# A change to a kernel

A Trainium2 kernel in raw Bass. Each change is traced through the code before it is run; then its result is given, and at the end why.

## The inputs

From the reference program:

~~~python
D_MODEL = 1024
BATCH = 1
SEQ = 512
DEPTH = 2
HEAD_DIM = 64
D_MIX = D_MODEL
D_FF = 2816
PLE_DIM = 256
ROPE_THETA = 10000.0
LN_EPS = 1e-5
RMS_EPS = 1e-6
NEG_INF = -1e30
LOG_FLOOR = 1e-30
ATTN_QBLK = 128
NSA_WIDTH = D_MIX // 4
NSA_HEADS = NSA_WIDTH // HEAD_DIM
NSA_KV = 1
CMP_LEN = 32
CMP_STRIDE = 16
CMP_HID = 256
SEL_BLOCK = 64
SEL_TOPN = 16
SEL_FORCE = 1e4
NSA_WINDOW = 512
NSA_QBLK = SEL_BLOCK
SWA_WIDTH = D_MIX // 4
SWA_HEADS = SWA_WIDTH // HEAD_DIM
SWA_KV = 2
SWA_WINDOW = 128
HGRN_WIDTH = D_MIX // 2
HGRN_HEADS = 4
HGRN_DIM = HGRN_WIDTH // HGRN_HEADS
HGRN_CHUNK = 64
N_IN = (NSA_WIDTH + 6 * NSA_KV * HEAD_DIM + 3 * NSA_HEADS
        + SWA_WIDTH + 2 * SWA_KV * HEAD_DIM + 4 * HGRN_WIDTH)
kernel_name = 'hybrid_nsa_swa_hgrn2_macaron_deepnorm'
_drawn_inputs = setup_inputs
def setup_inputs(seed: int = 0) -> dict:
    key = jax.random.key(seed)
    ks = jax.random.split(key, 20)
    f32 = jnp.float32
    beta = (8.0 * DEPTH) ** -0.25
    def nrm(k, shape, scale):
        return jax.random.normal(k, shape, f32) * scale
    return {
        'x': nrm(ks[0], (BATCH, SEQ, D_MODEL), 1.0),
        'p': nrm(ks[1], (DEPTH, BATCH, SEQ, PLE_DIM), 1.0),
        'ln_g': 1.0 + nrm(ks[2], (DEPTH, 3, D_MODEL), 0.02),
        'ln_b': nrm(ks[3], (DEPTH, 3, D_MODEL), 0.02),
        'ffn_w_gu': nrm(ks[4], (DEPTH, 2, D_MODEL, 2 * D_FF), D_MODEL ** -0.5),
        'ffn_w_down': nrm(ks[5], (DEPTH, 2, D_FF, D_MODEL), beta * D_FF ** -0.5),
        'w_in': nrm(ks[6], (DEPTH, D_MODEL, N_IN), D_MODEL ** -0.5),
        'w_out': nrm(ks[7], (DEPTH, D_MIX, D_MODEL), beta * D_MIX ** -0.5),
        'cmp_pos': nrm(ks[8], (DEPTH, CMP_LEN, HEAD_DIM), 0.1),
        'cmp_k_w1': nrm(ks[9], (DEPTH, CMP_LEN * HEAD_DIM, CMP_HID), (CMP_LEN * HEAD_DIM) ** -0.5),
        'cmp_k_w2': nrm(ks[10], (DEPTH, CMP_HID, HEAD_DIM), CMP_HID ** -0.5),
        'cmp_v_w1': nrm(ks[11], (DEPTH, CMP_LEN * HEAD_DIM, CMP_HID), (CMP_LEN * HEAD_DIM) ** -0.5),
        'cmp_v_w2': nrm(ks[12], (DEPTH, CMP_HID, HEAD_DIM), CMP_HID ** -0.5),
        'swa_sinks': nrm(ks[13], (DEPTH, SWA_HEADS), 0.5),
        'hgrn_lb_raw': nrm(ks[14], (DEPTH, HGRN_WIDTH), 0.1),
        'hgrn_norm_g': 1.0 + nrm(ks[15], (DEPTH, HGRN_WIDTH), 0.02),
        'ple_w': nrm(ks[16], (DEPTH, PLE_DIM, D_MODEL), beta * PLE_DIM ** -0.5),
        'ple_gate_w': nrm(ks[17], (DEPTH, D_MODEL, D_MODEL), D_MODEL ** -0.5),
        'ple_gate_b': nrm(ks[18], (DEPTH, D_MODEL), 0.02),
    }
def setup_inputs(seed=0):
    import zlib
    import numpy as np
    out = dict(_drawn_inputs(seed))
    spreads = {}
    factors = {'cmp_pos': 7.947,
     'cmp_k_w1': 4.628,
     'cmp_k_w2': 4.836,
     'swa_sinks': 8.0,
     'hgrn_lb_raw': 4.548,
     'hgrn_norm_g': 8.0,
     'ple_gate_b': 8.0}
    for name, (base, spread) in spreads.items():
        noise = np.random.default_rng([zlib.crc32(name.encode()), seed]).standard_normal(out[name].shape)
        drawn = base * np.exp(spread * noise) if base else spread * noise
        out[name] = __import__('jax').numpy.asarray(drawn.astype(out[name].dtype))
    for name, factor in factors.items():
        out[name] = (out[name] * factor).astype(out[name].dtype)
    return out
~~~

## The kernel

This version passes the check below. Parts that the changes do not touch are left out, as marked.

~~~python
from contextlib import ExitStack
import numpy as np
import concourse.bass as bass
from concourse import mybir
F32 = mybir.dt.float32
F32R = mybir.dt.float32r
ALU = mybir.AluOpType
ACT = mybir.ActivationFunctionType
AX = mybir.AxisListType
P = 128
D_MODEL, SEQ, DEPTH, D_FF, PLE_DIM = 1024, 512, 2, 2816, 256
HEAD_DIM, NSA_HEADS, SWA_HEADS, HGRN_HEADS = 64, 4, 4, 4
CMP_LEN, CMP_STRIDE, CMP_HID = 32, 16, 256
N_CMP = (SEQ - CMP_LEN) // CMP_STRIDE + 1
DT = D_MODEL // P
FT = D_FF // P
QT = SEQ // P
# ... lines 18 to 24 left out
LN_FLOOR = float(np.log(np.float32(1e-30)))
RAW, SPLIT = 3, 4
SBUF_BEGIN, SBUF_END = 16512, 229344
LEVELS = 7
T_Q, T_CMP, T_KK, T_VV, T_GATE, T_SQ, T_SK, T_SV, T_HQ, T_HF, T_HI, T_HG = 0, 2, 3, 4, 5, 6, 8, 9, 10, 14, 18, 22
C_ID, C_ROT, C_DUP, C_ROTDUP, C_BAND, C_CAUSAL, C_CMP = (P * k for k in range(7))
# ... lines 31 to 66 left out
def build(nc, x, p, ln_g, ln_b, ffn_w_gu, ffn_w_down, w_in, w_out, cmp_pos, cmp_k_w1, cmp_k_w2, cmp_v_w1,
          cmp_v_w2, swa_sinks, hgrn_lb_raw, hgrn_norm_g, ple_w, ple_gate_w, ple_gate_b, consts_d, rope_d, out):
    with ExitStack() as whole:
# ... lines 70 to 75 left out
        ps = whole.enter_context(nc.psum_tensor("banks", [P, 8, 512], F32))
        low = [SBUF_BEGIN]
        ident = place(low, "ident", [P, P])
        mean_w = place(low, "mean_w", [P, P])
# ... lines 80 to 89 left out
        STAGE_END = high[0]
        xhi = place(high, "xhi", [P, DT, SEQ], F32R)
        xT = place(high, "xT", [P, DT, SEQ])
        par = place(high, "par", [P, P])
        xsum = place(high, "xsum", [P, SEQ])
# ... lines 95 to 101 stand in the diff
                "misc_in": 16 * 4, "aux_in": 16 * 3, "rope_in": 16 * 2, "made": 4, "out_act": 15, "out_dve": 11,
                "a0": 4, "d0": 4, "a1": 4, "d1": 4, "d2": 4, "p2": 4, "lev_exp": 8, "a2": 4, "d3": 4, "c_mm": 16, "att_done": 16,
                "b4_mm": 17, "b4_out": 17, "st_mm": 12, "st_out": 12, "pv_done": 16, "o_raw": 4, "sq_done": 4, "ms_mm": 4,
                "ms_out": 4, "rs_act": 4, "o_done": 4, "pos_turned": 1, "pos_out": 1, "blk_zero": 1, "blk_done": 2,
                "rope_mm": 6, "rope_step": 6, "rope_out": 6, "swapped": 4,
# ... lines 107 to 111 left out
        sems = {name: nc.alloc_semaphore(name) for name in SIZE}
# ... lines 113 to 116 left out
        def upto(name, i, n):
            size = SIZE[name]
            if isinstance(size, int):
                return sems[name], size * i + n
            return sems[name], (i // len(size)) * sum(size) + sum(size[:i % len(size)]) + n
# ... lines 122 to 129 left out
        def add(src, kt, n=P, split=True, cmp=None):
# ... lines 131 to 194 left out
        def split_hi(act, n):
            if n >= TOTAL:
                return
            c = split_at[n]
            act.wait_ge(raw_in[c % RAW], arrived(c))
            if n >= SPLIT:
                act.wait_ge(sems["mm_done"], n - SPLIT + 1)
            act.activation(part_view(whi, n), raw_view(c).rearrange("p k n -> p (k n)"), ACT.Copy).then_inc(sems["hi_done"], 1)
        def split_lo(dve, n):
            if n >= TOTAL:
                return
            dve.wait_ge(sems["hi_done"], n + 1)
            dve.tensor_tensor(part_view(wlo, n), raw_view(split_at[n]).rearrange("p k n -> p (k n)"), part_view(whi, n),
                              ALU.subtract).then_inc(sems["lo_done"], 1)
        def ahead(s):
            return (4, 5) if s == 3 else (6, 7) if s == 4 else (s + 3,)
        def three(pe, bank, w_hi, w_lo, x_hi, x_lo, first, last):
            pe.matmul(bank, w_hi, x_hi, start=first, stop=False)
            pe.matmul(bank, w_hi, x_lo, start=False, stop=False)
            return pe.matmul(bank, w_lo, x_hi, start=False, stop=last)
        def multiply(pe, n, bank, hi, lo, first=True, last=True, ks=None, ready=None, finish=True):
# ... lines 216 to 219 left out
            for i, k in enumerate(ks):
                if ready:
                    ready(k)
                mm = three(pe, ps[:, bank, :], whi[:, slot, k, :], wlo[:, slot, k, :], hi(k), lo(k),
                           first and i == 0, last and i == len(ks) - 1)
            if finish:
                mm.then_inc(sems["mm_done"], 1)
        def multiply_first(pe, n, banks, version):
            for u in range(3):
                pe.wait_ge(sems["lo_done"], n + u + 1)
            for k in range(DT + 1):
# ... lines 231 to 236 left out
                if k:
                    pe.wait_ge(*upto("x_lo", version, k))
                    for u in range(3):
                        slot = (n + u) % SPLIT
                        mm = pe.matmul(ps[:, banks[u], :], whi[:, slot, k - 1, :], xlo[:, k - 1, :], start=False, stop=(k == DT))
                        if k == DT:
                            mm.then_inc(sems["mm_done"], 1)
# ... lines 244 to 259 stand in the diff
                pe.matmul(ps[:, 3, 0:C_HG - C_MASK], ident_r[:], mask_r[:], start=True, stop=True)
        def norm_act(act, i, version, between):
            layer, which = i // 3, i % 3
            act.wait_ge(*upto("mean_mm", i, 1))
            act.activation(shift[:], ps[:, 6, :], ACT.Square).then_inc(sems["d2_out"], 1)
            act.wait_ge(*upto("v_out", i, 1))
            then(act, "act", act.activation(shift[:], xsum[:], ACT.Ln))
            act.activation(shift[:], shift[:], ACT.Exp, scale=-0.5).then_inc(sems["r_out"], 1)
            for j in range(DT):
# ... lines 269 to 271 left out
                act.activation(xhi[:, j, :], xT[:, j, :], ACT.Identity, bias=b, scale=g).then_inc(sems["x_hi"], 1)
                act.activation(xT[:, j, :], xT[:, j, :], ACT.Identity, bias=b, scale=g).then_inc(sems["affine"], 1)
                if j == 4:
                    between()
        def x_low(dve, i, version, j):
            dve.wait_ge(*upto("affine", i, j + 1))
            dve.wait_ge(*upto("x_hi", version, j + 1))
            dve.tensor_tensor(xlo[:, j, :], xT[:, j, :], xhi[:, j, :], ALU.subtract).then_inc(sems["x_lo"], 1)
        def norm_dve(dve, i, version, eps, between=None):
            t, r = xsum[:], shift[:]
# ... lines 282 to 285 left out
            def take_mean(j):
                return dve.tensor_tensor(xT[:, j, :], xT[:, j, :], ps[:, 6, :], ALU.subtract)
# ... lines 288 to 290 left out
            dve.scalar_tensor_tensor(out=t, in0=ps[:, 7, :], scalar=eps, in1=r, op0=ALU.add, op1=ALU.subtract).then_inc(sems["v_out"], 1)
            centred = [count(take_mean(0)), count(take_mean(1))]
            dve.wait_ge(*upto("r_out", i, 1))
            then(dve, "dve", dve.tensor_tensor(t, t, r, ALU.mult))
            then(dve, "dve", dve.scalar_tensor_tensor(out=t, in0=t, scalar=-0.5, in1=r, op0=ALU.mult, op1=ALU.mult))
            then(dve, "dve", dve.scalar_tensor_tensor(out=t, in0=t, scalar=1.5, in1=r, op0=ALU.add, op1=ALU.mult))
            for j in range(DT):
                if j > 1:
                    dve.wait_ge(sems["dve_step"], centred[j])
                dve.tensor_tensor(xT[:, j, :], xT[:, j, :], t, ALU.mult).then_inc(sems["scaled"], 1)
# ... lines 301 to 321 left out
        def ffn_pe(pe, layer, half):
# ... lines 323 to 329 left out
            for j in range(DT):
                for part, (k0, kt) in enumerate(DOWN):
                    if part == 0 and j >= 2:
                        pe.wait_ge(*(upto("y_raw", i, j - 1) if j < 4 else upto("y_ok", i, j - 1)))
# ... lines 334 to 339 left out
                    if (j, part) == (2, 0):
                        m0_pe(pe, i, 2)
                    if (j, part) == (3, 0) and half:
                        pe.wait_ge(*upto("p_in", layer, 16 * QT))
                        for k in range(PT_):
                            for t in range(QT):
                                mm = pe.transpose(ps[:, 2 + k, t * P:(t + 1) * P], pin[:, t, k * P:(k + 1) * P], ident[:])
                            mm.then_inc(sems["p_turned"], 1)
                    if (j, part) == (DT - 1, 1):
                        pe.wait_ge(*upto("acc", i, DT - 2))
                        pe.matmul(ps[:, 6, :], mean_w[:], xsum[:], start=True, stop=False)
                        pe.wait_ge(*upto("sq_used", i, DT - 1))
                        pe.matmul(ps[:, 7, :], mean_w[:], sqsum[:], start=True, stop=False)
            if half:
                embed_pe(pe, layer, 0, (0,))
            pe.wait_ge(*upto("y_ok", i, DT))
            pe.matmul(ps[:, 6, :], mean_w[:], xT[:, DT - 1, :], start=False, stop=True).then_inc(sems["mean_mm"], 1)
            pe.wait_ge(*upto("squared", i, DT))
            pe.matmul(ps[:, 7, :], mean_w[:], sq_f[(DT - 1) % 2], start=False, stop=True).then_inc(sems["sq_mm"], 1)
# ... lines 359 to 364 left out
                act.wait_ge(sems["mm_done"], n0 + 2 * q + 1)
# ... lines 366 to 402 left out
        def ffn_dve(dve, layer, half):
            f, i, version, n0 = ffn_of(layer, half)
            def product(q):
                dve.wait_ge(*upto("gate_done", f, q + 1))
                dve.wait_ge(sems["mm_done"], n0 + 2 * q + 2)
                if q >= 2:
                    dve.wait_ge(*upto("h_lo", f, q - 1))
                dve.tensor_tensor(prod[:, q % 2, :], gate[:, q % 2, :], ps[:, 2 * (q % 2) + 1, :], ALU.mult).then_inc(sems["h_done"], 1)
            def hidden_lo(q):
                dve.wait_ge(*upto("h_hi", f, q + 1))
                dve.tensor_tensor(hlo[:, q, :], prod[:, q % 2, :], hhi[:, q, :], ALU.subtract).then_inc(sems["h_lo"], 1)
            def evict(j):
                dve.wait_ge(sems["mm_done"], n0 + UP + 3 * j + 3)
                if j < 2:
                    dve.scalar_tensor_tensor(out=xT[:, j, :], in0=xT[:, j, :], scalar=2.0 * ALPHA, in1=ps[:, 4 + j % 2, :],
                                             op0=ALU.mult, op1=ALU.add).then_inc(sems["y_raw"], 1)
                else:
                    dve.tensor_tensor(xT[:, j, :], xT[:, j, :], ps[:, 4 + j % 2, :], ALU.add).then_inc(sems["y_ok"], 1)
            for s in range(3, UP + 3 * DT):
# ... lines 422 to 435 left out
                if (j, part) == (2, 2):
                    shift_dve(dve, i, 2)
                    for k in range(2):
                        dve.tensor_tensor(xT[:, k, :], xT[:, k, :], shift[:], ALU.subtract).then_inc(sems["y_ok"], 1)
# ... lines 440 to 443 left out
                if half and (j, part) == (5, 1):
                    for k in range(PT_):
                        dve.wait_ge(*upto("p_hi", layer, k + 1))
                        dve.tensor_tensor(plo[:, k, :], ps[:, 2 + k, :], phi[:, k, :], ALU.subtract).then_inc(sems["p_lo"], 1)
# ... lines 448 to 451 left out
        def ffn_pool(pool, layer, half):
            i = ffn_of(layer, half)[1]
            for j in range(1, DT - 1):
                pool.wait_ge(*upto("y_ok", i, j + 1))
                if j > 1:
                    pool.wait_ge(*upto("acc", i, j - 1))
                pool.tensor_tensor(xsum[:], xT[:, 0, :] if j == 1 else xsum[:], xT[:, j, :], ALU.add).then_inc(sems["acc"], 1)
                pool.wait_ge(*upto("squared", i, j + 1))
                if j > 1:
                    pool.wait_ge(*upto("sq_used", i, j))
                pool.tensor_tensor(sqsum[:], sq_f[0] if j == 1 else sqsum[:], sq_f[j % 2], ALU.add).then_inc(sems["sq_used"], 2 if j == 1 else 1)
# ... lines 463 to 470 left out
        E_BANK, G_BANK = (0, 1, 2, 6, 7, 0, 4, 5), (3, 4, 5, 1, 2, 3, 6, 7)
        def embed_pe(pe, layer, at_, tiles):
# ... lines 473 to 477 left out
            for j in tiles:
# ... lines 479 to 481 left out
                for k in range(PT_):
                    mm = three(pe, ps[:, E_BANK[j], :], hi[:, k, m * P:(m + 1) * P], lo[:, k, m * P:(m + 1) * P],
                               phi[:, k, :], plo[:, k, :], k == 0, k == PT_ - 1)
            if tiles[-1] == whole_[-1]:
                mm.then_inc(sems["mm_done"], 1)
        def turn_out(pe, layer, tiles):
            for j in tiles:
# ... lines 489 to 491 left out
                for t in range(QT):
                    mm = pe.transpose(ps[:, j % 4, t * P:(t + 1) * P], xT[:, j, t * P:(t + 1) * P], ident[:])
                mm.then_inc(sems["turned"], 1)
# ... lines 495 to 512 left out
        def ple_act(act, layer):
# ... lines 514 to 516 left out
                act.wait_ge(sems["mm_done"], n0 + piece[j] + 1)
# ... lines 518 to 521 left out
            def x_high(j):
                act.wait_ge(sems["mm_done"], n0 + 11)
                act.wait_ge(*upto("e_done", layer, max(j + 1, 6)))
                act.activation(xhi[:, j, :], xT[:, j, :], ACT.Copy).then_inc(sems["x_hi"], 1)
            for j in range(3):
                sigm(j)
                split_hi(act, n0 + 5 + j)
            split_hi(act, n0 + 8)
            for j in range(3, 6):
                sigm(j)
                split_hi(act, n0 + 6 + j)
            split_hi(act, n0 + 12)
            sigm(6)
            split_hi(act, n0 + 13)
            if layer < DEPTH - 1:
# ... lines 537 to 541 left out
                split_hi(act, n0 + 14)
# ... lines 543 to 548 left out
        def ple_dve(dve, layer):
            n0 = first_of["ple", layer]
            def combine(j):
                dve.wait_ge(*upto("e_act", layer, j + 1))
                then(dve, "dve", dve.scalar_tensor_tensor(out=prod[:, j % 2, :], in0=gate[:, j % 2, :], scalar=1.0,
                                                          in1=ps[:, E_BANK[j], :], op0=ALU.add, op1=ALU.mult))
                dve.scalar_tensor_tensor(out=xT[:, j, :], in0=prod[:, j % 2, :], scalar=0.5, in1=xT[:, j, :],
                                         op0=ALU.mult, op1=ALU.add).then_inc(sems["e_done"], 1)
            def x_lower(j):
                dve.wait_ge(*upto("x_hi", 4 * layer + 4, j + 1))
                dve.tensor_tensor(xlo[:, j, :], xT[:, j, :], xhi[:, j, :], ALU.subtract).then_inc(sems["x_lo"], 1)
            for j in range(3):
                combine(j)
                split_lo(dve, n0 + 5 + j)
            split_lo(dve, n0 + 8)
            for j in range(3, 6):
                combine(j)
                split_lo(dve, n0 + 6 + j)
            split_lo(dve, n0 + 12)
            combine(6)
            split_lo(dve, n0 + 13)
            if layer < DEPTH - 1:
# ... lines 571 to 575 left out
                split_lo(dve, n0 + 14)
# ... lines 577 to 582 left out
        lev = place(at_m, "lev", [P, 2 * LEVELS, SEQ])
# ... lines 584 to 608 left out
        sums = place(at_m, "sums", [P, 2, 2])
        rec = place(at_m, "rec", [P, 2, 2])
        e_sink = place(at_m, "e_sink", [P, 2, 2])
        assert at_m[0] <= STAGE_END
        var, rms, pos2 = xsum, shift, kd_t[0:CMP_LEN, :]
# ... lines 614 to 620 stand in the diff
        vc = qkd[:, 1, 0:4 * HEAD_DIM].rearrange("p (a n) -> p a n", a=4)
        hid_v = qkd[:, 2, 0:2 * P].rearrange("p (m a n) -> p m a n", m=2, a=4)
        H, STEPS, FIRST_STEP, N_IN = HGRN_HEADS, HGRN_HEADS * QT, 7, 26
        FIRST_ROPE, LATE = 19, FIRST_STEP + STEPS
        ROPE = ((T_SQ, T_SQ), (T_SQ + 1, T_SQ + 1), (T_SK, T_SK), (T_Q, T_HQ + 1), (T_Q + 1, T_HF + 1), (T_KK, T_KK))
# ... lines 626 to 638 left out
        def chunk_tile(s):
            return lev[:, ORDER[s] - T_HG, :] if ORDER[s] >= T_HG else proj[:, ORDER[s], :]
        def level(h, lv):
            return lev[:, LEVELS * (h % 2) + lv, :]
# ... lines 643 to 666 left out
        def in_pe(pe, layer):
            i, version, n0 = mix_of(layer)
            def values_turned(h):
# ... lines 670 to 672 left out
                for c in range(QT):
                    mm = pe.transpose(ps[:, 4, tokens(c)], proj[:, T_HI + h, tokens(c)], ident[:])
                mm.then_inc(sems["b4_mm"], 1)
            def products(n):
# ... lines 677 to 694 left out
                else:
                    pe.wait_ge(*upto("b4_out", layer, 4 * H))
                    projected(pe, layer, T_VV)
                    for c in range(QT):
                        mm = pe.transpose(ps[:, 4, tokens(c)], proj[:, T_VV, tokens(c)], ident[:])
                    mm.then_inc(sems["b4_mm"], 1)
# ... lines 701 to 720 left out
            for s in range(3, N_IN):
# ... lines 722 to 731 left out
                for h in range(H):
                    if n == squares_step(h) + 1:
# ... lines 734 to 742 left out
                        pe.matmul(ps[:, 7, :], mean_w[:], rms[:], start=True, stop=True).then_inc(sems["ms_mm"], 1)
# ... lines 744 to 749 left out
                if s == LATE:
                    pe.wait_ge(*upto("b4_out", layer, 4 * H + 1))
                    projected(pe, layer, T_GATE)
                    for c in range(QT):
                        mm = pe.transpose(ps[:, 4, 32 * c:32 * c + 32], proj[0:32, T_GATE, tokens(c)], ident[0:32, 0:32])
                    mm.then_inc(sems["gate_turned"], 1)
                if s == LATE + 1:
                    pe.wait_ge(*upto("o_raw", layer, H))
                    projected(pe, layer, T_SV)
                    for c in range(QT):
                        mm = pe.transpose(ps[:, 6, tokens(c)], proj[:, T_SV, tokens(c)], ident[:])
                    mm.then_inc(sems["sv_turned"], 1)
        def in_act(act, layer):
            i, version, n0 = mix_of(layer)
            def out(s):
                act.wait_ge(sems["mm_done"], n0 + s + 1)
# ... lines 766 to 799 left out
            for s in range(3, N_IN + 1):
# ... lines 801 to 823 left out
                for g in range(H):
                    if n == squares_step(g):
# ... lines 826 to 828 left out
                        act.activation(rms[:], proj[:, T_HI + g, :], ACT.Square).then_inc(sems["sq_done"], 1)
# ... lines 830 to 848 left out
        def in_dve(dve, layer):
            i, version, n0 = mix_of(layer)
            def out(s):
                dve.wait_ge(sems["mm_done"], n0 + s + 1)
                dve.tensor_copy(chunk_tile(s), ps[:, chunk_bank(s), :]).then_inc(sems["out_dve"], 1)
            def part(h, k):
# ... lines 855 to 864 left out
                if k == 1:
# ... lines 866 to 872 left out
                    dve.scalar_tensor_tensor(out=karg[:], in0=karg[:], scalar=one_m, in1=cum[:],
                                             op0=ALU.subtract, op1=ALU.add).then_inc(sems["d1"], 1)
                if k == 2:
# ... lines 876 to 881 left out
                    dve.tensor_tensor(kd_of(h).rearrange("p (c n) -> p c n", n=P), last,
                                      karg[:, :].rearrange("p (c n) -> p c n", n=P), ALU.subtract).then_inc(sems["d2"], 1)
                if k == 3:
# ... lines 885 to 891 left out
                    dve.tensor_tensor(qd_of(h), qd_of(h), proj[:, T_HQ + h, :], ALU.mult).then_inc(sems["d3"], 1)
            def keep_state(n):
# ... lines 894 to 899 left out
                else:
                    dve.wait_ge(*upto("st_out", layer, 3 * h + c))
                    dve.scalar_tensor_tensor(out=state[:, c % 2, :], in0=state[:, (c - 1) % 2, :], scalar=dec[:, h % 2, c:c + 1],
                                             in1=ps[:, 5, 0:P], op0=ALU.mult, op1=ALU.add).then_inc(sems["st_out"], 1)
# ... lines 904 to 916 left out
            def rotate(r):
# ... lines 918 to 921 left out
                dve.tensor_tensor(karg[:], ps[:, 7, :], sin[:], ALU.mult)
                dve.tensor_tensor(dst, src, cos[:], ALU.mult).then_inc(sems["rope_step"], 1)
# ... lines 924 to 939 left out
            for s in range(3, N_IN + 1):
# ... lines 941 to 945 left out
                for m in ahead(s):
                    if m < N_IN:
                        split_lo(dve, n0 + m)
# ... lines 949 to 957 left out
                for g in range(H):
# ... lines 959 to 961 left out
                    if n == squares_step(g) + 1:
                        dve.wait_ge(*upto("ms_mm", layer, g + 1))
                        dve.tensor_scalar(var[:], ps[:, 7, :], float(D_MODEL // P), RMS_EPS, ALU.mult, ALU.add).then_inc(sems["ms_out"], 1)
# ... lines 965 to 975 left out
        def scaled_head(dve, layer, g):
            o = proj[:, T_HI + g, :]
            dve.wait_ge(*upto("rs_act", layer, g + 1))
            then(dve, "dve", dve.tensor_tensor(var[:], var[:], rms[:], ALU.mult))
            then(dve, "dve", dve.scalar_tensor_tensor(out=var[:], in0=var[:], scalar=-0.5, in1=rms[:], op0=ALU.mult, op1=ALU.mult))
            then(dve, "dve", dve.scalar_tensor_tensor(out=var[:], in0=var[:], scalar=1.5, in1=rms[:], op0=ALU.add, op1=ALU.mult))
            dve.scalar_tensor_tensor(out=o, in0=var[:], scalar=par[:, PNG + H * layer + g:PNG + H * layer + g + 1], in1=o,
                                     op0=ALU.mult, op1=ALU.mult).then_inc(sems["o_done"], 1)
        def open_gates(dve, layer):
            dve.wait_ge(*upto("gates_in", layer, 1))
            then(dve, "dve", dve.tensor_scalar(gates[:], gates[:], 0.5, 0.5, ALU.mult, ALU.add))
            then(dve, "dve", dve.tensor_scalar(anyv[:], c_mat(C_CMP, 1), -1.0, None, ALU.is_ge))
            g0 = gates[:, 0, :].rearrange("p (h b) -> p b h", b=3)[:, 0]
            then(dve, "dve", dve.tensor_scalar(g0, g0, anyv[:, 0:1], None, ALU.mult))
        def gated(dve, layer, h):
            dve.wait_ge(*chunk_out(layer, ORDER.index(T_HG + h)))
            dve.wait_ge(*upto("o_done", layer, h + 1))
            dve.tensor_tensor(proj[:, T_HI + h, :], proj[:, T_HI + h, :], lev[:, h, :], ALU.mult).then_inc(sems["hg_gated"], 1)
        def in_pool(pool, layer):
# ... lines 995 to 1000 left out
            for h in range(H):
# ... lines 1002 to 1004 left out
                for lv in range(LEVELS):
                    d = pool.tensor_tensor(pairs(level(h, lv), lv, 0), last_of(cum[:], lv), pairs(karg[:], lv, 0), ALU.subtract)
# ... lines 1007 to 1031 left out
        SWA, SLC, WIN = range(3)
        SWA_N, GROUPS = 2 * QT, 4
        units = [(SWA, g, i, max(i - 1, 0)) for g in range(2) for i in range(QT)]
        units += [(kind, g, i, 0) for g in range(2) for i in range(QT) for kind in (SLC, WIN)]
        UNITS = len(units)
# ... lines 1037 to 1043 stand in the diff
        SPLIT_TURNS = (3, 5, 6, 8, 13, 14, 15, 16, 18, 19, 20, 21)
        def width(n):
            kind, g, i, k0 = units[n]
            return (i + 1 - k0) * P
        def c_mat(c, n=P):
# ... lines 1049 to 1058 left out
        def heads_pe(pe, layer):
            i_norm, version, n0 = mix_of(layer)
            w0 = n0 + N_IN
            def scores(n):
# ... lines 1063 to 1079 left out
                for hh in range(2):
                    mm = pe.matmul(ps[:, score_bank(n) + hh, w_ - wm:w_], ident_r[:], c_mat(C_CAUSAL + P - wm, wm), start=False, stop=True)
                mm.then_inc(sems["s_ready"], 1)
            def evicted(n):
                pe.wait_ge(*upto("ev_act", layer, n + 1))
            def turn(n):
# ... lines 1086 to 1090 left out
                for hh in range(2):
                    b, c0 = (4, 2 * P * hh) if units[n][0] == SWA else (4 + hh, 0)
                    for c in range(width(n) // P):
                        mm = pe.transpose(ps[:, b, c0 + c * P:c0 + (c + 1) * P], prob[n % 3][:, hh, tokens(c)], ident[:])
                mm.then_inc(sems["pt_ready"], 1)
            def values(n):
# ... lines 1097 to 1103 left out
                for c in range(blocks):
                    for hh in range(2):
                        mm = pe.matmul(ps[half(hh), 6, tokens(i)], value_of(kind, g, k0 + c), prob_t[:, n % 3, hh, tokens(c)],
                                       start=(c == 0 and (kind == SWA or (kind == SLC and i == 0))),
                                       stop=(kind == SWA and c == blocks - 1))
                if n in ENDS[2:]:
                    pe.wait_ge(*upto("pct_out", layer, 1))
                    for i4 in range(QT):
                        for hh in range(2):
                            mm = pe.matmul(ps[half(hh), 6, tokens(i4)], vc[:, (2 * i4 + hh) % 4, :], pt_cmp[:, tokens(2 * g + i4 // 2)],
                                           start=False, stop=(i4 == QT - 1))
                mm.then_inc(sems["v_done"], 1)
            def compressed(n):
                if n in CMP_TURNS:
# ... lines 1118 to 1123 left out
                    for k in range(4):
                        for kv, one in enumerate((at_k, at_v)):
                            mm = pe.matmul(ps[32 * kv:32 * kv + 32, 5, 0:CMP_HID], blocks_of(kv)[:, 4 * c + k, :], w_cmp(one)[:, k, :],
                                           start=(c == 0 and k == 0), stop=(c == 3 and k == 3))
                    mm.then_inc(sems["cmp_mm"], 1)
                if n == HID_TURN:
                    pe.wait_ge(*upto("half_done", layer, 3))
                    pe.wait_ge(*upto("hid_dve", layer, 1))
                    for m in range(2):
                        mm = pe.transpose(ps[:, 7, 64 * m:64 * m + 64], hid_t[:, m * P:(m + 1) * P], ident[0:64, 0:64])
                    mm.then_inc(sems["hid_turned"], 1)
                if n == KC_TURN:
# ... lines 1136 to 1139 left out
                    for m in range(2):
                        mm = pe.matmul(ps[:, 7, P:P + HEAD_DIM], hid_v[:, m].rearrange("p a n -> p (a n)"), w2v[:, m, :],
                                       start=(m == 0), stop=(m == 1))
                    mm.then_inc(sems["kc_mm"], 1)
                if n == SC_TURN:
                    pe.wait_ge(*upto("kc_out", layer, 6))
                    masks = c_mat(C_CMP, QT * NC).rearrange("p (i z n) -> p i z n", z=1, n=NC).broadcast_to([P, QT, 2, NC])
                    for g in range(2):
                        pe.matmul(ps[:, 7, g * 2 * QT * NC:(g + 1) * 2 * QT * NC], ident_r[:], masks, start=True, stop=False)
                        for i in range(QT):
                            o = ps[:, 7, (g * QT + i) * 2 * NC:(g * QT + i + 1) * 2 * NC]
                            mm = pe.matmul(o, proj[:, T_Q + g, tokens(i)], kc[:, :, :].rearrange("p s n -> p (s n)"), start=False, stop=(i == QT - 1))
                    mm.then_inc(sems["sc_ready"], 1)
                if n == PCT_TURN:
                    pe.wait_ge(*upto("pc_done", layer, 1))
                    pe.wait_ge(*upto("half_done", layer, 4))
                    for u4 in range(4):
                        mm = pe.transpose(ps[:, 7, tokens(u4)], p_cmp[:, 4 * u4:4 * u4 + 4, :].rearrange("p u n -> p (u n)"), ident[:])
                    mm.then_inc(sems["pct_ready"], 1)
            def chunk(n):
# ... lines 1160 to 1167 left out
                else:
                    pe.wait_ge(*upto("half_done", layer, c))
                multiply(pe, w0 + c, 7, lambda k: xhi[:, KH + k, :], lambda k: xlo[:, KH + k, :])
            def att_piece(a, ks, bank, first=True, last=True):
# ... lines 1172 to 1178 stand in the diff
            compressed(-1)
            for n in range(UNITS + 4):
                if n >= 4:
                    values(n - 4)
# ... lines 1183 to 1189 left out
                if n >= UNITS:
                    a = n - UNITS
                    pe.wait_ge(*upto("exp_done", layer, UNITS if a >= 2 else UNITS - 1))
                    pe.wait_ge(*upto("o_lo", layer, GROUPS - 1))
                    att_piece(a, (2, 3, 0), ATT_BANK[a], last=False)
# ... lines 1195 to 1214 stand in the diff
            squared(DT - 1).then_inc(sems["sq_mm"], 1)
            keep_on(pe, 32)
        def heads_act(act, layer):
            i_norm, version, n0 = mix_of(layer)
            w0 = n0 + N_IN
# ... lines 1220 to 1222 left out
            def between(n):
                if n < H:
                    act.wait_ge(sems["mm_done"], w0)
# ... lines 1226 to 1250 left out
                if n in SPLIT_TURNS:
                    split_hi(act, w0 + SPLIT_TURNS.index(n))
# ... lines 1253 to 1270 left out
                    e.then_inc(sems["exp_done"], 1)
                if n - 4 in ENDS:
                    out_hi(ENDS.index(n - 4))
                between(n)
# ... lines 1275 to 1286 stand in the diff
            i_norm, version, n0 = mix_of(layer)
            w0 = n0 + N_IN
            def between(n):
                if n - 1 in CHUNK_TURNS:
                    c = CHUNK_TURNS.index(n - 1)
                    dve.wait_ge(sems["mm_done"], w0 + c + 1)
                    dve.scalar_tensor_tensor(out=xT[:, c, :], in0=xT[:, c, :], scalar=ALPHA, in1=ps[:, 7, :],
                                             op0=ALU.mult, op1=ALU.add).then_inc(sems["half_done"], 1)
# ... lines 1295 to 1299 left out
                if 1 <= n <= H:
                    dve.wait_ge(*upto("hg_hi", layer, n))
                    dve.tensor_tensor(xlo[:, 3 + n, :], proj[:, T_HI + n - 1, :], xhi[:, 3 + n, :], ALU.subtract).then_inc(sems["hg_lo"], 1)
                if n == HID_DVE:
                    dve.wait_ge(*upto("hid_act", layer, 1))
                    dve.scalar_tensor_tensor(out=hid_t, in0=hid_t, scalar=1.0, in1=ps[0:64, 5, 0:CMP_HID],
                                             op0=ALU.add, op1=ALU.mult).then_inc(sems["hid_dve"], 1)
                if n == SC_TURN:
# ... lines 1308 to 1310 left out
                    dve.tensor_tensor(p_cmp, sc, st_cmp[:, 0, :, None].broadcast_to([P, UN, NC]), ALU.subtract).then_inc(sems["sc_sub"], 1)
                if n == SC_TURN + 1:
# ... lines 1313 to 1315 left out
                    for g in range(2):
                        gc = gates[:, :, :].rearrange("p i (h b) -> p b i h", b=3)[:, 0, :, 2 * g:2 * g + 2]
                        rc = st_cmp[:, 2, 2 * QT * g:2 * QT * (g + 1)].rearrange("p (i s) -> p i s", s=2)
                        then(dve, "dve", dve.tensor_tensor(rc, rc, gc, ALU.mult))
                    dve.tensor_tensor(p_cmp, p_cmp, st_cmp[:, 2, :, None].broadcast_to([P, UN, NC]), ALU.mult).then_inc(sems["pc_done"], 1)
            def row_max(n):
# ... lines 1322 to 1327 left out
                if kind == SWA:
                    two_sinks = sinks[:, SWA_HEADS * layer + 2 * g:SWA_HEADS * layer + 2 * g + 2]
                    then(dve, "dve", dve.scalar_tensor_tensor(out=m2, in0=m2, scalar=SCALE, in1=two_sinks, op0=ALU.mult, op1=ALU.max))
                    dve.tensor_tensor(es, two_sinks, m2, ALU.subtract)
                    dve.tensor_scalar(nb2, m2, -1.0, None, ALU.mult).then_inc(sems["nb_ready"], 1)
                else:
                    dve.tensor_scalar(nb2, m2, -SCALE, None, ALU.mult).then_inc(sems["nb_ready"], 1)
            def normalise(n):
# ... lines 1336 to 1341 left out
                if kind != SWA:
                    gk = gates[:, i, :].rearrange("p (h b) -> p b h", b=3)[:, kind, 2 * g:2 * g + 2]
                    then(dve, "dve", dve.tensor_tensor(r2, r2, gk, ALU.mult))
                for hh in range(2):
                    p_ = prob[n % 3][:, hh, 0:w_]
                    d = dve.tensor_scalar(p_, p_, rec[:, n % 2, hh:hh + 1], None, ALU.mult)
                d.then_inc(sems["p_norm"], 1)
            def out_lo(g):
                dve.wait_ge(*upto("o_hi", layer, g + 1))
                j = GROUP_TILE[g]
                dve.tensor_tensor(xlo[:, j, :], ps[:, 6, :], xhi[:, j, :], ALU.subtract).then_inc(sems["o_lo"], 1)
            for n in range(UNITS + 4):
                if n < UNITS:
                    row_max(n)
                if n - 1 in SPLIT_TURNS:
                    split_lo(dve, w0 + SPLIT_TURNS.index(n - 1))
                if 1 <= n <= UNITS:
                    normalise(n - 1)
                if n - 4 in ENDS:
                    out_lo(ENDS.index(n - 4))
                between(n)
            def add(a, bank, sem):
# ... lines 1364 to 1370 stand in the diff
                return steps["dve"]
# ... lines 1372 to 1378 stand in the diff
            less(2, "y_ok")
            less(3, "y_ok")
            for a in range(4, DT):
                dve.wait_ge(sems["dve_step"], ready)
# ... lines 1383 to 1397 stand in the diff
        lbs = place(at_s, "lbs", [P, 6, HGRN_HEADS])
        masks = place(at_s, "masks", [P, C_HG - C_MASK])
        xo = xin
        def start_sp(sp, state):
# ... lines 1402 to 1415 left out
        def start_pool(pool):
            pool.memset(mean_w[:], 1.0 / D_MODEL)
            pool.memset(hgp[:, 0, 1, :], 0.0).then_inc(sems["fixed"], 1)
        def start_pe(pe):
            pe.wait_ge(sems["ident_in"], 16)
            for j in range(DT):
# ... lines 1422 to 1425 left out
                for t in range(QT):
                    mm = pe.transpose(ps[:, 3 + j % 5, tokens(t)], xin[:, t, tokens(j)], ident[:])
                mm.then_inc(sems["turned"], 1)
# ... lines 1429 to 1431 left out
        def start_act(act):
            act.preload_act_table_set("natural_log_exp_and_others")
            for j in range(DT):
                act.wait_ge(*upto("emptied", 0, j + 1))
                act.activation(xhi[:, j, :], xT[:, j, :], ACT.Copy).then_inc(sems["x_hi"], 1)
                if j in (1, 2, 3, 5):
                    split_hi(act, (1, 2, 3, 5).index(j))
# ... lines 1439 to 1447 left out
        def start_dve(dve):
            for j in range(DT + 1):
                if j < DT:
                    dve.wait_ge(*upto("turned", 0, j + 1))
                    dve.tensor_copy(xT[:, j, :], ps[:, 3 + j % 5, :]).then_inc(sems["emptied"], 1)
                if j:
                    dve.wait_ge(*upto("x_hi", 0, j))
                    dve.tensor_tensor(xlo[:, j - 1, :], xT[:, j - 1, :], xhi[:, j - 1, :], ALU.subtract).then_inc(sems["x_lo"], 1)
                if j in (2, 3, 4, 6):
                    split_lo(dve, (2, 3, 4, 6).index(j))
# ... lines 1458 to 1461 left out
            dve.tensor_scalar(gbh[:], par[:, PGB:PGB + DT * DEPTH], 0.5, None, ALU.mult)
            dve.tensor_tensor(lbs[:, 0, :], r0, r1, ALU.max).then_inc(sems["lbt"], 1)
            dve.wait_ge(sems["lbt"], 2)
            dve.tensor_tensor(lbs[:, 1, :], r0, lbs[:, 0, :], ALU.subtract)
            dve.tensor_tensor(lbs[:, 2, :], r1, lbs[:, 0, :], ALU.subtract).then_inc(sems["lbt"], 1)
# ... lines 1467 to 1469 left out
            dve.tensor_tensor(hgp[:, 1, 1, :], lbs[:, 1, :], lbs[:, 5, :], ALU.subtract).then_inc(sems["lbt"], 1)
            dve.tensor_tensor(hgp[:, 1, 0, :], lbs[:, 2, :], lbs[:, 5, :], ALU.subtract).then_inc(sems["lbt"], 1)
# ... lines 1472 to 1476 left out
            for l in range(DEPTH):
                d = dve.tensor_tensor(hgp[:, l, 2, :], hgp[:, l, 1, :], hgp[:, l, 0, :], ALU.subtract)
# ... lines 1479 to 1550 left out
~~~

## The check

Each version is built for the chip and then run in the instruction-level simulator with its race detector on. The run must end, and the outputs must be finite and agree with the reference within bounds. A version can fail by a data race, a semaphore race, a deadlock, NaN or inf, wrong values, a read of memory that it has not written, or a refusal by the build. The simulator fills memory that was never written with NaN and refuses most reads of bytes that still belong to an earlier tile.

## Change 1, to the kernel above

~~~diff
--- before.py
+++ after.py
@@ -95,7 +95,7 @@
         shift = place(high, "shift", [P, SEQ])
         xlo = place(high, "xlo", [P, DT, SEQ], F32R)
         PG, PB, PGB, PNG, PLB = 0, 24 * DEPTH, 48 * DEPTH, 56 * DEPTH, 60 * DEPTH
-        SIZE = {"y_raw": (2, 4, 2), "y_ok": DT, "m0_mm": 1, "squared": DT, "sq_used": DT - 1, "acc": DT - 2,
+        SIZE = {"y_raw": (2, 4, 2), "y_ok": DT, "m0_mm": 1, "squared": DT, "sq_used": DT - 1, "acc": (6, 4, 6),
                 "mean_mm": 1, "sq_mm": 1, "d2_out": 1, "v_out": 1, "r_out": 1, "scaled": DT, "affine": DT, "x_hi": DT, "x_lo": DT,
                 "gate_done": FT, "h_done": FT, "h_hi": FT, "h_lo": FT,
                 "p_in": 16 * QT, "p_turned": PT_, "p_hi": PT_, "p_lo": PT_, "e_act": DT, "e_done": DT,
@@ -244,16 +244,16 @@
         def squares_act(act, i, sq, tiles):
             for j in tiles:
                 act.wait_ge(*upto("y_ok", i, j + 1))
-                if j >= 2:
-                    act.wait_ge(*upto("sq_used", i, j - 1))
-                act.activation(sq[j % 2], xT[:, j, :], ACT.Square).then_inc(sems["squared"], 1)
+                if j >= len(sq):
+                    act.wait_ge(*upto("sq_used", i, j - len(sq) + 1))
+                act.activation(sq[j % len(sq)], xT[:, j, :], ACT.Square).then_inc(sems["squared"], 1)
         def shift_dve(dve, i, tiles):
             dve.wait_ge(*upto("m0_mm", i, 1))
             then(dve, "dve", dve.tensor_scalar(shift[:], ps[:, 6, :], float(DT // tiles), None, ALU.mult))
-        def m0_pe(pe, i, tiles):
+        def m0_pe(pe, i, tiles, bank=6):
             for j in range(tiles):
                 pe.wait_ge(*upto("y_raw", i, j + 1))
-                mm = pe.matmul(ps[:, 6, :], mean_w[:], xT[:, j, :], start=(j == 0), stop=(j == tiles - 1))
+                mm = pe.matmul(ps[:, bank, :], mean_w[:], xT[:, j, :], start=(j == 0), stop=(j == tiles - 1))
             mm.then_inc(sems["m0_mm"], 1)
         def keep_on(pe, n):
             for _ in range(n):
@@ -614,7 +614,7 @@
         cos, sin = lsp, lsg
         prob = [lev[:, 4:6, :], lev[:, 6:8, :], lev[:, 2:4, :]]
         prob_t = lev[:, 8:14, :].rearrange("p (a b) n -> p a b n", b=2)
-        sq_m = [lev[:, 0, :], lev[:, 1, :]]
+        sq_m = [lev[:, j, :] for j in range(4)]
         hid_t = karg[0:64, 0:CMP_HID]
         p_cmp = cum[:, :].rearrange("p (u n) -> p u n", n=NC)
         pt_cmp = qkd[:, 0, :]
@@ -1037,7 +1037,7 @@
         ENDS = (QT - 1, 2 * QT - 1, 4 * QT - 1, 6 * QT - 1)
         GROUP_TILE = (2, 3, 0, 1)
         KH = DT // 2
-        ATT_BANK = (2, 3, 0, 1, 4, 5, 2, 3)
+        ATT_BANK, M0_BANK = (2, 3, 0, 1, 4, 5, 3, 0), 2
         CMP_TURNS = (-1, 1, 3, 5)
         HID_ACT, HID_DVE, HID_TURN, KC_TURN, SC_TURN, PCT_TURN = 6, 7, 8, 9, 10, 12
         CHUNK_TURNS = (4, 6, 7, 11, 14, 15, 16, 17)
@@ -1172,7 +1172,7 @@
                 multiply(pe, w0 + DT + a, bank, lambda k: xhi[:, k, :], lambda k: xlo[:, k, :], first=first, last=last, ks=ks, finish=last)
             def squared(j):
                 pe.wait_ge(*upto("squared", i_norm, j + 1))
-                return pe.matmul(ps[:, 7, :], mean_w[:], sq_m[j % 2], start=(j == 0), stop=(j == DT - 1))
+                return pe.matmul(ps[:, 7, :], mean_w[:], sq_m[j % 4], start=(j == 0), stop=(j == DT - 1))
             pe.wait_ge(*upto("rope_out", layer, 3))
             pe.wait_ge(*upto("swapped", layer, 2))
             scores(0)
@@ -1195,20 +1195,18 @@
             pe.wait_ge(*upto("o_lo", layer, GROUPS))
             for a in range(4):
                 att_piece(a, (1,), ATT_BANK[a], first=False)
-            m0_pe(pe, i_norm, 2)
+            m0_pe(pe, i_norm, 2, M0_BANK)
             att_piece(4, None, ATT_BANK[4])
             att_piece(5, None, ATT_BANK[5])
+            pe.wait_ge(*upto("y_raw", i_norm, 2))
+            att_piece(6, None, ATT_BANK[6])
             for j in range(2):
                 squared(j).then_inc(sems["sq_used"], 1)
-            pe.wait_ge(*upto("y_raw", i_norm, 1))
-            att_piece(6, None, ATT_BANK[6])
-            for j in range(2, 4):
+            pe.wait_ge(*upto("y_raw", i_norm, 3))
+            att_piece(7, None, ATT_BANK[7])
+            for j in range(2, DT - 1):
                 squared(j).then_inc(sems["sq_used"], 1)
-            pe.wait_ge(*upto("y_raw", i_norm, 2))
-            att_piece(7, None, ATT_BANK[7])
-            for j in range(4, DT - 1):
-                squared(j).then_inc(sems["sq_used"], 1)
-            pe.wait_ge(*upto("acc", i_norm, DT - 2))
+            pe.wait_ge(*upto("acc", i_norm, DT - 4))
             pe.matmul(ps[:, 6, :], mean_w[:], xsum[:], start=True, stop=False)
             pe.wait_ge(*upto("y_ok", i_norm, DT))
             pe.matmul(ps[:, 6, :], mean_w[:], xT[:, DT - 1, :], start=False, stop=True).then_inc(sems["mean_mm"], 1)
@@ -1275,12 +1273,13 @@
             act.preload_act_table_set("natural_log_exp_and_others")
             for a in range(4, DT):
                 split_hi(act, w0 + DT + a)
-            squares_act(act, i_norm, sq_m, range(4))
-            for m in range(2):
-                split_hi(act, w0 + 2 * DT + m)
-            squares_act(act, i_norm, sq_m, (4, 5, 6))
+            squares_act(act, i_norm, sq_m, (0, 1, 2))
+            split_hi(act, w0 + 2 * DT)
+            squares_act(act, i_norm, sq_m, (3, 4))
+            split_hi(act, w0 + 2 * DT + 1)
+            squares_act(act, i_norm, sq_m, (5,))
             split_hi(act, w0 + 2 * DT + 2)
-            squares_act(act, i_norm, sq_m, (7,))
+            squares_act(act, i_norm, sq_m, (6, 7))
             norm_act(act, i_norm, version + 1, lambda: split_hi(act, w0 + 2 * DT + 3))
             act.preload_act_table_set("silu_and_others")
         def heads_dve(dve, layer):
@@ -1364,7 +1363,8 @@
                 dve.wait_ge(sems["mm_done"], w0 + DT + a + 1)
                 dve.tensor_tensor(xT[:, a, :], xT[:, a, :], ps[:, bank, :], ALU.add).then_inc(sems[sem], 1)
             def less(a, sem):
-                return dve.tensor_tensor(xT[:, a, :], xT[:, a, :], shift[:], ALU.subtract).then_inc(sems[sem], 1)
+                return dve.scalar_tensor_tensor(out=xT[:, a, :], in0=ps[:, M0_BANK, :], scalar=-float(DT // 2), in1=xT[:, a, :],
+                                                op0=ALU.mult, op1=ALU.add).then_inc(sems[sem], 1)
             def pre(a):
                 less(a, "dve_step")
                 steps["dve"] += 1
@@ -1372,7 +1372,7 @@
             for a in range(4):
                 add(a, ATT_BANK[a], "y_raw")
                 split_lo(dve, w0 + DT + 4 + a)
-            shift_dve(dve, i_norm, 2)
+            dve.wait_ge(*upto("m0_mm", i_norm, 1))
             ready = pre(4)
             less(0, "y_ok")
             less(1, "y_ok")
@@ -1383,15 +1383,18 @@
                 add(a, ATT_BANK[a], "y_ok")
                 if a < DT - 1:
                     ready = pre(a + 1)
+                if a in (4, 5):
                     split_lo(dve, w0 + 2 * DT + a - 4)
+            split_lo(dve, w0 + 2 * DT + 2)
             norm_dve(dve, i_norm, version + 1, LN_EPS, lambda: split_lo(dve, w0 + 2 * DT + 3))
         def heads_pool(pool, layer):
             i = mix_of(layer)[0]
-            for j in range(1, DT - 1):
+            pool.wait_ge(*upto("y_ok", i, 3))
+            for j in range(3, DT - 1):
                 pool.wait_ge(*upto("y_ok", i, j + 1))
-                if j > 1:
-                    pool.wait_ge(*upto("acc", i, j - 1))
-                pool.tensor_tensor(xsum[:], xT[:, 0, :] if j == 1 else xsum[:], xT[:, j, :], ALU.add).then_inc(sems["acc"], 1)
+                if j > 3:
+                    pool.wait_ge(*upto("acc", i, j - 3))
+                pool.tensor_tensor(xsum[:], xT[:, 2, :] if j == 3 else xsum[:], xT[:, j, :], ALU.add).then_inc(sems["acc"], 1)
         at_s = [low[0]]
         xin = place(at_s, "xin", [P, QT, D_MODEL])
         rows = place(at_s, "rows", [P, P])
~~~

### Trace

1. The hunks in order.
   - `SIZE`: `acc` goes from 6 per norm to `(6, 4, 6)`.
   - `squares_act`: ring length and `sq_used` wait follow `len(sq)`. `m0_pe` takes a `bank`.
   - `sq_m`: four tiles, `lev[:, 0..3]`.
   - `ATT_BANK` becomes `(2, 3, 0, 1, 4, 5, 3, 0)`, with `M0_BANK = 2`.
   - `squared(j)` reads `sq_m[j % 4]`.
   - PE tail of `heads_pe`: m0 goes to bank 2; pieces 6 and 7 and the squares are reordered; the `acc` wait is for 4.
   - ACT tail: squares and splits are interleaved differently.
   - `less`: a `scalar_tensor_tensor` from PSUM bank 2 replaces the subtraction of `shift`.
   - DVE: `shift_dve(dve, i_norm, 2)` becomes a bare wait on `m0_mm`.
   - DVE loop: the third `split_lo` moves after the loop.
   - `heads_pool`: sums tiles 2 to 6 only.

2. `acc` counting. `upto` gives `(i // 3) * 16 + sum(size[:i % 3]) + n`. `y_raw` already has `(2, 4, 2)`, so i % 3 == 1 is the mixer. Its pool loop runs j = 3, 4, 5, 6: four increments. The FFN loops run j = 1..6: six. For j = 4 the pool waits for acc 1, for j = 6 acc 3; PE waits for 4. The totals agree.

3. Are tiles 0 and 1 lost from the mean? `mean_w` is 1/1024, so m0 is sum(x0, x1)/1024 per token. `less` adds -4·m0, the mean over those 256 features. Afterwards tiles 0 and 1 sum to zero per token apart from rounding. `xsum` (tiles 2..6) plus `xT[:, DT - 1, :]` therefore still gives the mean, and no wrong value comes from this.

4. Squares ring. `prob[2]` is `lev[:, 2:4, :]`, and the last unit, n = 23, uses it (23 % 3 = 2). ACT writes `sq_m[2]` after `y_ok` 3. DVE posts that after `add(3)`, which waited for mm_done w0+12. PE issued those pieces behind unit 23's transposes and value products, and the Trainium skill's TensorE page says matmuls complete in program order. The overlay on `prob[2]` is thus ordered.
   Reuse: j = 4 waits for `sq_used` 1 and overwrites slot 0 after `squared(0)`; j = 7 waits for 4 and overwrites slot 3 after `squared(3)`. For the FFN, `sq_f` is defined on unseen lines; its visible uses are `% 2`, and with two entries the waits are unchanged.

5. Banks. m0 enters bank 2 (piece 0's bank) after `y_raw` 1, once `add(0)` has read it. Piece 6 enters bank 3 (piece 1's) after `y_raw` 2. Piece 7 enters bank 0 (piece 2's) after `y_raw` 3. Squares use bank 7 and the mean bank 6. `keep_on` writes bank 3 after PE's wait for `y_ok` DT, so after `add(6)` read it. While DVE reads bank 2 for `less`, PE uses banks 4, 5, 3, 7, 0 and 6. No bank conflict is visible.

6. Deadlock? `split_hi(w0+16)` needs mm_done w0+13 (piece 4). j = 4 needs `sq_used` 1, posted after piece 6, which needs only the split at w0+14 (done by ACT and DVE earlier) and `y_raw` 2. `split_hi(w0+17)` needs piece 5; DVE's `split_lo(w0+17)` follows it at a = 5. `squared(2)` comes after piece 7, whose needs are `y_raw` 3 and its split. `split_hi(w0+18)` needs mm_done w0+15 (piece 6). j = 6 and 7 need `sq_used` 3 and 4, which PE posts from squares 2 and 3, already written. The chain advances.

7. Operands of `less`: in0 in PSUM, in1 and out in SBUF, all fp32, with one PSUM tensor input. That is legal, and m0 is written before the `m0_mm` wait ends.

8. What left with `shift_dve`? It held `wait m0_mm` and `then(dve, "dve", ...)`, whose visible uses put it between dependent DVE instructions, as an increment of `dve_step` followed by a wait. That wait on a later DVE instruction stood between the four adds and the four `less` calls. Only the `m0_mm` wait remains.

9. Which `less` reads are still covered? The DVE stream is now: add(0), split_lo(w0+12), add(1), split_lo(w0+13), add(2), split_lo(w0+14), add(3), split_lo(w0+15), wait m0_mm, less(4), less(0), less(1), less(2), less(3), then wait dve_step.
   - less(0) and less(1): `m0_pe` waited for `y_raw` 1 and 2, so `m0_mm` implies add(0) and add(1) are complete. Covered.
   - less(2): it reads and rewrites `xT[:, 2, :]`, which add(2) wrote, with `y_raw` 3 as completion signal.
   - less(3): the same with `xT[:, 3, :]` and `y_raw` 4.

10. Does any wait between imply `y_raw` 3 or 4? `split_lo(w0+14)` and `(w0+15)` wait on `hi_done`; ACT's `split_hi` depends on the raw weights and mm_done up to w0+12, from PE pieces that need no add(2). `add(3)` waits for mm_done w0+12. `m0_mm` needs `y_raw` 2 only. PE's `wait_ge` for `y_raw` 3 stands after piece 6, and DVE takes nothing from behind it before less(2). `dve_step` is waited for only after less(3). So nothing does.

11. Does queue order on DVE suffice? The Trainium skill's Vector engine page says the drain does not make a same-engine read-after-write safe, though one intervening DVE instruction removed the stale read in its measurement. On silicon the several instructions between would likely hide it. The check is a race detector, though, which asks for an ordering. The kernel itself guards such pairs: `gated` on DVE waits for DVE's own `o_done`, `keep_state` for its own `st_out`, `norm_dve` for `centred[j]`, and `add(a)` for `ready` even with a `split_lo` between. less(2) and less(3) have no such guard.

12. Remaining places. The pool's first write of `xsum` follows `y_ok` 4, after DVE's `scaled_head` uses. `split_lo(w0+18)` after the loop waits for `hi_done`, which ACT reaches. `add(4)` onward still waits for `ready`. Whether later-stage DMAs touch `lev[:, 2:4]` early is on unseen lines.

13. Weighing: arithmetic, banks, counts and progress hold. The one fault found is the read-after-write from add(2) to less(2), then add(3) to less(3), on `xT`, unordered by any semaphore on every schedule once the `then` in `shift_dve` is gone. The forecast is a data race reported at less(2) in the first layer; the doubt is whether the detector credits the instructions in between.

Verdict before the run: it fails with a data race (chance of passing: 17 in 100).

### Result

The version failed with a data race.

~~~text
RaceCondition: Single-core race (core 0)
READ(xT_60) without proper synchronization with prior op WRITE(xT_60) which is DVE instruction #713, but this READ is only synchronized with DVE instructions through #711.
Prior Instruction I-16758 : DVE TensorTensor wait:S[mm_done]>=105 out=[dt.float32@xT_60_set+1024:[[4096, 128], [1, 512]]] in=[dt.float32@xT_60_set+1024:[[4096, 128], [1, 512]], dt.float32@banks_set:[[4096, 128], [1, 512]]] op=AluOpType.add  update:S[y_raw]++1
Current Instruction I-16769 : DVE TensorScalarPtr out=[dt.float32@xT_60_set+1024:[[4096, 128], [1, 512]]] in=[dt.float32@banks_set+1024:[[4096, 128], [1, 512]], -4, dt.float32@xT_60_set+1024:[[4096, 128], [1, 512]]] op0=AluOpType.mult reverse0=False op1=AluOpType.add reverse1=False apply_transpose=False is_tensor_scalar_addr=False is_scalar_tensor_tensor=True is_tensor_tensor_scan=False negate_second_output=False  update:S[y_ok]++1
~~~

## Trying a fix

Step 9 found it. Write #713, I-16758, is add(2), which waits for mm_done 105 and raises y_raw; I-16769 is less(2), covered only through #711, add(1). A wait for y_raw 4 supplies the order for less(2) and less(3) together.

~~~diff
--- before.py
+++ after.py
@@ -1374,4 +1374,5 @@
                 split_lo(dve, w0 + DT + 4 + a)
             dve.wait_ge(*upto("m0_mm", i_norm, 1))
+            dve.wait_ge(*upto("y_raw", i_norm, 4))
             ready = pre(4)
             less(0, "y_ok")
~~~

The mixer raises y_raw four times, all in adds issued before this wait, so it cannot block, and it orders all four adds before every less. It changes no count and takes no space. The next y_raw increment comes from DVE after the wait. The remaining risk is a second fault that the first one hid, around the longer squares ring, the reused banks or code on left-out lines; the trace found none there. Chance of passing: 85 in 100.

The patched version passed the check.

The run confirms that the added wait closes the race, and the check finds no second fault behind it; the patched version was not run on a chip. The patch cures the fault with a real ordering and keeps the whole change. It gives up a little freedom: `ready = pre(4)`, `less(0, "y_ok")` and `less(1, "y_ok")` now also wait for add(3), which they do not need.

## Why change 1 failed

A later DVE read needs a semaphore that reaches the write, or an explicit drain between them, even on one queue. The check's message asks for synchronization, and the Trainium skill's Vector page denies that the drain after every DVE op gives it. Before the change, the `then` in `shift_dve` likely covered these lines; its body is not printed. That page measured one intervening DVE instruction removing the stale read, and five or six stand here, so likely only the checker objects.

The trace in hindsight. Steps 8 to 10 hold and decided it. Step 8 rested on the unprinted body of `then`. The "first layer" of step 13 fits as well: 68 FFN chunks plus 26 plus 11 gives the printed 105, taking two chunks per `FT` tile and three per output tile.

The result settles step 13's doubt: the detector gives no credit for the instructions in between. The patched version keeps the ring, the banks and the `acc` counts, which supports steps 2 to 6 in simulation.

To carry over. When an edit removes a DVE instruction together with its completion wait, list, for read-after-write as here, every earlier DVE write that the wait also covered. Then check that each later read of those bytes still has a semaphore reaching that write, directly or through another engine's wait, or an explicit drain after it, whatever the number of instructions between.
